# A change to a kernel

A Trainium2 kernel in Tile for eight cores. Each change is traced through the code before it is run; then its result is given, and at the end why.

## The inputs

From the reference program:

~~~python
D_MODEL = 1024
BATCH = 1
SEQ = 512
DEPTH = 2
D_MIX = D_MODEL
CHUNK = 128
A_GROUPS = 4
A_WIDTH = D_MIX // 4
A_HEAD = A_WIDTH // A_GROUPS
B_GROUPS = 4
B_WIDTH = D_MIX // 4
CONV_W = 3
C_HEADS = 4
C_WIDTH = D_MIX // 2
C_HEAD = C_WIDTH // C_HEADS
ROPE_BASE = 10000.0
D_PROJ = 2 * A_WIDTH + 3 * B_WIDTH + 4 * C_WIDTH
D_FF = 2816
MACARON = 0.5
EPS = 1e-6
kernel_name = "hybrid_gmlp_shortconv_retention_macaron"
_drawn_inputs = setup_float32
def setup_float32(seed: int = 0) -> dict:
    key = jax.random.key(0)
    ks = jax.random.split(key, 18)
    f32 = jnp.float32
    def w(k, shape, fan_in):
        return jax.random.normal(k, shape, f32) * (fan_in ** -0.5)
    def gain(k, shape):
        return 1.0 + 0.1 * jax.random.normal(k, shape, f32)
    return {
        "x": jax.random.normal(ks[0], (BATCH, SEQ, D_MODEL), f32),
        "ffn1_norm": gain(ks[1], (DEPTH, D_MODEL)),
        "ffn1_w_gate": w(ks[2], (DEPTH, D_MODEL, D_FF), D_MODEL),
        "ffn1_w_up": w(ks[3], (DEPTH, D_MODEL, D_FF), D_MODEL),
        "ffn1_w_down": w(ks[4], (DEPTH, D_FF, D_MODEL), D_FF),
        "mix_norm": gain(ks[5], (DEPTH, D_MODEL)),
        "w_in": w(ks[6], (DEPTH, D_MODEL, D_PROJ), D_MODEL),
        "gmlp_v_norm": gain(ks[7], (DEPTH, A_WIDTH)),
        "gmlp_w_s": w(ks[8], (DEPTH, A_GROUPS, CHUNK, CHUNK), CHUNK),
        "gmlp_b_s": 1.0 + 0.1 * jax.random.normal(ks[9], (DEPTH, A_GROUPS, CHUNK), f32),
        "conv_w": w(ks[10], (DEPTH, CONV_W, B_WIDTH), CONV_W),
        "ret_gn": gain(ks[11], (DEPTH, C_WIDTH)),
        "w_out": w(ks[12], (DEPTH, D_MIX, D_MODEL), D_MIX),
        "ffn2_norm": gain(ks[13], (DEPTH, D_MODEL)),
        "ffn2_w_gate": w(ks[14], (DEPTH, D_MODEL, D_FF), D_MODEL),
        "ffn2_w_up": w(ks[15], (DEPTH, D_MODEL, D_FF), D_MODEL),
        "ffn2_w_down": w(ks[16], (DEPTH, D_FF, D_MODEL), D_FF),
        "final_norm": gain(ks[17], (D_MODEL,)),
    }
def setup_float32(seed=0):
    import zlib
    import numpy as np
    out = dict(_drawn_inputs(seed))
    spreads = {}
    factors = {}
    for name, (base, spread) in spreads.items():
        noise = np.random.default_rng([zlib.crc32(name.encode()), seed]).standard_normal(out[name].shape)
        drawn = base * np.exp(spread * noise) if base else spread * noise
        out[name] = __import__('jax').numpy.asarray(drawn.astype(out[name].dtype))
    for name, factor in factors.items():
        out[name] = (out[name] * factor).astype(out[name].dtype)
    return out
def setup_inputs():
    return {k: jnp.asarray(v).astype(jnp.bfloat16) for k, v in setup_float32(0).items()}
~~~

## The kernel

This version passes the check below. Lines that stand in the diff are not repeated here, as marked.

~~~python
import math
import ml_dtypes
import numpy as np
import concourse.bass as bass
from concourse import mybir
BF = mybir.dt.bfloat16
F32 = mybir.dt.float32
ALU = mybir.AluOpType
ACT = mybir.ActivationFunctionType
SYNC = mybir.DependencyInfo(mybir.DependencyClass.Sync, mybir.DependencyReason.DATA)
NCORE = 8
S, D, FF = 512, 1024, 2816
FL = FF // NCORE
DEPTH = 2
NCH = 4
KT = D // 128
EPS = 1e-6
MT = [(0, 128), (128, 128), (256, 96)]
PW = 640
ALL8 = ("core_a", "core_b", "hbm")
def input_shard_spec():
    spec = {}
    for f in ("ffn1", "ffn2"):
        spec[f + "_w_gate"] = (None, None, ALL8)
        spec[f + "_w_up"] = (None, None, ALL8)
        spec[f + "_w_down"] = (None, ALL8, None)
    spec["w_in"] = (None, ALL8, None)
    return spec
def _const_bf16():
    ident = np.eye(128, dtype=np.float64)
    a = np.arange(16)
    sel = (np.arange(128)[:, None] % 16 == a[None, :]).astype(np.float64)
    shifts = []
    for i in range(2):
        m = np.zeros((128, 128))
        for t in range(128):
            s = t - 2 + i
            if s >= 0:
                m[s, t] = 1.0
        shifts.append(m)
    halos = []
    for i in range(2):
        m = np.zeros((128, 128))
        for t in range(128):
            s = t - 2 + i
            if s < 0:
                m[128 + s, t] = 1.0
        halos.append(m)
    half = 64
    inv = np.power(np.float32(10000.0), -np.arange(half, dtype=np.float32) / np.float32(half))
    ang = (np.arange(S, dtype=np.float32)[:, None] * inv[None, :]).astype(np.float64)
    cos = np.cos(ang).reshape(NCH, 128, half).transpose(1, 0, 2).reshape(128, NCH * half)
    sin = np.sin(ang).reshape(NCH, 128, half).transpose(1, 0, 2).reshape(128, NCH * half)
    cols = [ident, sel, 0.5 * sel, *shifts, *halos, np.ones((128, 1)), np.zeros((128, 1)), cos, sin]
    return np.ascontiguousarray(np.concatenate(cols, axis=1).astype(ml_dtypes.bfloat16))
def _const_f32():
    ident16 = np.zeros((128, 16))
    ident16[:16] = np.eye(16)
    ones = np.ones((128, 128))
    neghalf = np.full((128, 1), -0.5)
    return np.ascontiguousarray(np.concatenate([ident16, ones, neghalf], axis=1).astype(np.float32))
def _const_core():
    out = np.zeros((NCORE, 128, 132), dtype=np.float64)
    t = np.arange(128)
    for c in range(NCORE):
        h = c // 2
        lg = math.log1p(-(2.0 ** (-5.0 - h)))
        scale = 128.0 ** -0.5
        mask = (t[None, :] >= t[:, None]).astype(np.float64)
        out[c, :, 0:128] = mask * (scale * np.exp(-lg * (t + 1.0)))[:, None]
        out[c, :, 128] = scale * np.exp(lg * (127.0 - t))
        out[c, :, 129] = EPS / np.exp(2.0 * lg * (t + 1.0))
        out[c, :, 130] = np.exp(lg * 128.0)
        out[c, :, 131] = 4.0 * EPS
    return np.ascontiguousarray(out.astype(np.float32))
def kernel(tc, ins, outs):
    nc = tc.nc
    G = [list(range(NCORE))]
    pid = nc.sync.partition_id()
    hd = nc.sync.snap(pid // 2)
    odd = nc.sync.snap(pid % 2)
    pid_v = nc.vector.partition_id()
    cb_np, cf_np, cc_np = _const_bf16(), _const_f32(), _const_core()
    cb_d = nc.inline_tensor(cb_np, name="const_bf")
    cf_d = nc.inline_tensor(cf_np, name="const_f32")
    cc_d = nc.inline_tensor(cc_np, name="const_core")
    import contextlib
    with contextlib.ExitStack() as es:
# ... lines 89 to 98 stand in the diff
        o = 0
        ident = cb[:, 0:128]
        sel1 = cb[:, 128:144]
        selh = cb[:, 144:160]
        shift = [cb[:, 160:288], cb[:, 288:416], ident]
        halo = [cb[:, 416:544], cb[:, 544:672]]
        ones_b = cb[:, 672:673]
        cosv = cb[:, 674:674 + 256].rearrange("p (n f) -> p n f", n=NCH)
        sinv = cb[:, 930:930 + 256].rearrange("p (n f) -> p n f", n=NCH)
        ident16 = cf[0:16, 0:16]
        ones16 = cf[0:16, 16:144]
        neghalf = cf[:, 144:145]
        decay = cc[:, 0:128]
        zeta = cc[:, 128:129]
        epsc = cc[:, 129:130]
        gamc = cc[:, 130:131]
        eps4 = cc[:, 131:132]
        xs = [cst.tile([128, D], BF, name=f"xs{n}") for n in range(NCH)]
        nc.sync.dma_start(out=xs[0][:], in_=ins["x"][0, 0:128, :])
        nc.sync.dma_start(out=cb[:], in_=cb_d[:])
        nc.sync.dma_start(out=cf[:], in_=cf_d[:])
        gB = cst.tile([128, D], BF, name="gB")
        nc.sync.dma_start(out=gB[:], in_=ins["ffn1_norm"][0:1, :].to_broadcast([128, D]))
        warm = cst.tile([128, 1], F32, name="warm")
        nc.scalar.activation(warm[0:16, :], cf[0:16, 144:145], ACT.Silu)
        W = {}
        def ffn_tiles(l, f):
            W[l, f] = (
                wts.tile([128, KT, FL], BF, name=f"wg{l}{f}"),
                wts.tile([128, KT, FL], BF, name=f"wu{l}{f}"),
                wts.tile([128, 3, D], BF, name=f"wd{l}{f}"),
            )
        def ffn_loads(l, f):
            wg, wu, wd = W[l, f]
            out = []
            for nm, t in (("gate", wg), ("up", wu)):
                src = ins[f"{f}_w_{nm}"][l].rearrange("(k p) f -> p k f", p=128)
                for k in range(0, KT, 4):
                    out.append((t[:, k:k + 4, :], src[:, k:k + 4, :]))
            for j, (m0, mw) in enumerate(MT):
                out.append((wd[0:mw, j, :], ins[f"{f}_w_down"][l, m0:m0 + mw, :]))
            return out
        for l in range(DEPTH):
            for f in ("ffn1", "ffn2"):
                ffn_tiles(l, f)
        def emit_load(pair, after=None):
            d = nc.sync.dma_start(out=pair[0], in_=pair[1])
            if after is not None:
# ... lines 147 to 162 stand in the diff
            ins["mix_norm"][1], ins["ffn2_norm"][1], None,
        ]
        g8 = cst.tile([8, 6, 128], BF, name="g8")
        for i, s_ in enumerate(gsrc):
            src = ins["final_norm"][:] if s_ is None else s_
            nc.sync.dma_start(out=g8[:, i, :], in_=src.rearrange("(k p) -> k p", p=128))
        nc.sync.dma_start(out=cc[:], in_=cc_d[bass.ds(pid, 1)].rearrange("o p f -> (o p) f"))
        wraw = [None] * DEPTH
        wst = [None] * DEPTH
        win = [wts.tile([128, KT, PW], BF, name=f"win{l}") for l in range(DEPTH)]
        wout = [wts.tile([128, D], BF, name=f"wout{l}") for l in range(DEPTH)]
        wsn = [cst.tile([128, 128], BF, name=f"wsn{l}") for l in range(DEPTH)]
        wsT = [cst.tile([128, 128], BF, name=f"wsT{l}") for l in range(DEPTH)]
        bsc = [cst.tile([128, 1], BF, name=f"bsc{l}") for l in range(DEPTH)]
        bsh = [cst.tile([128, 1], F32, name=f"bsh{l}") for l in range(DEPTH)]
        vgB = [cst.tile([128, 32], BF, name=f"vgB{l}") for l in range(DEPTH)]
        cwB = [cst.tile([128, 3, 32], BF, name=f"cwB{l}") for l in range(DEPTH)]
        gnB = [cst.tile([128, 64], BF, name=f"gnB{l}") for l in range(DEPTH)]
        def mix_small_loads(l, after=None):
            def ld(o_, i_):
                emit_load((o_, i_), after)
            ld(wout[l][0:32, :], ins["w_out"][l, bass.ds(pid * 32, 32), :])
            ld(wout[l][32:64, :], ins["w_out"][l, bass.ds(pid * 32 + 256, 32), :])
            ld(wout[l][64:128, :], ins["w_out"][l, bass.ds(pid * 64 + 512, 64), :])
            ld(wsn[l][:], ins["gmlp_w_s"][l, bass.ds(hd, 1)].rearrange("o t s -> (o t) s"))
            ld(bsc[l][:], ins["gmlp_b_s"][l, bass.ds(hd, 1)].rearrange("o (t u) -> (o t) u", u=1))
            ld(vgB[l][:], ins["gmlp_v_norm"][l:l + 1, bass.ds(pid * 32, 32)].to_broadcast([128, 32]))
            ld(gnB[l][:], ins["ret_gn"][l:l + 1, bass.ds(pid * 64, 64)].to_broadcast([128, 64]))
# ... lines 191 to 197 stand in the diff
            nc.gpsimd.affine_select(
                out=wsT[l][:], in_=tmp[:], pattern=[[1, 128]], compare_op=ALU.is_ge,
                fill=0.0, base=0, channel_multiplier=-1,
            )
            nc.vector.tensor_scalar(bsh[l][:], bsc[l][:], 0.5, None, ALU.mult)
        def mix_win_load(l, after=None):
            wraw[l] = wts.tile([128, 3328], BF, name="wraw")
# ... lines 205 to 215 stand in the diff
                for s_ in range(2):
                    cp(dst[:, :, s_, :], src)
            vsrc = r[:, 2304:2816].rearrange("p (h s f) -> p h s f", s=2, f=64)
            for s_ in range(2):
                dst = t[:, :, 256 + 64 * s_:320 + 64 * s_].rearrange("p (h s) f -> p h s f", s=2)
                cp(dst[:, :, 0, :], vsrc[:, :, s_, :])
                cp(dst[:, :, 1, :], vsrc[:, :, 1 - s_, :])
            cp(t[:, :, 384:448], r[:, 2816:3328].rearrange("p (c f) -> p c f", c=8))
            cp(t[:, :, 448:480], r[:, 0:256].rearrange("p (c f) -> p c f", c=8))
            asrc = r[:, 256:512].rearrange("p (h s f) -> p h s f", s=2, f=32)
            for s_ in range(2):
                dst = t[:, :, 480 + 32 * s_:512 + 32 * s_].rearrange("p (h s) f -> p h s f", s=2)
                cp(dst[:, :, 0, :], asrc[:, :, s_, :])
                cp(dst[:, :, 1, :], asrc[:, :, 1 - s_, :])
# ... lines 230 to 238 stand in the diff
            tc.collective(
                replica_groups=G,
                shared_outs=[t[:] for t in recv + xTg + fin + win],
                sems=NS,
            )
        )
        sem_i = [0]
        def exchange(out_ap, in_ap, **kw):
            s_ = coll.sems[sem_i[0]]
# ... lines 248 to 329 stand in the diff
            nc.vector.tensor_tensor(t2[:], qk[:], sn.unsqueeze(1).to_broadcast([128, 4, 64]), ALU.mult)
            rot = act.tile([128, 2, 2, 64], BF, name="rot")
            t1v = t1[:].rearrange("p (q h) f -> p q h f", h=2)
# ... lines 333 to 387 stand in the diff
            nc.vector.scalar_tensor_tensor(z2[:], th[:], 1.0, ab[:, 0:96], ALU.add, ALU.mult)
            st2 = act.tile([128, 6], F32, name="st2")
            mv2 = act.tile([128, 2], F32, name="mv2")
            nc.vector.bn_stats(st2[:], z2[:, 32:96])
            nc.vector.bn_aggr(mv2[:], st2[:])
            ve2 = act.tile([128, 1], F32, name="ve2")
            nc.vector.tensor_scalar(ve2[:], mv2[:, 1:2], 4.0 * EPS, None, ALU.add)
            ra = act.tile([128, 1], F32, name="ra")
# ... lines 396 to 423 stand in the diff
                if j == 0:
# ... lines 425 to 439 stand in the diff
            nc.scalar.activation(sq[:], xr[:], ACT.Square)
# ... lines 441 to 446 stand in the diff
            ms = act.tile([16, 1], F32, name="ms2")
# ... lines 448 to 512 stand in the diff
~~~

## The check

Each version is built for the chip and then run in the instruction-level simulator with its race detector on. The run must end, and the outputs must be finite and agree with the reference within bounds. A version can fail by a data race, a semaphore race, a deadlock, NaN or inf, wrong values, a read of memory that it has not written, or a refusal by the build. The simulator fills memory that was never written with NaN and refuses most reads of bytes that still belong to an earlier tile. Tile gives a tile its slot at its first write; tiles of one tag take their slots in the order in which the code first writes them, while other ready work may be reordered; a deadlock over slots is found when the kernel is built. The race detector takes semaphore waits and drains, with what follows from them, as order. Queue order serves between TensorE's matmuls and transposes, except in the row-tile case below; on another engine it does not order a compute instruction's write after an earlier compute instruction's read, whatever the distance. It also counts as data races, when nothing orders them, two engines on one PSUM bank and 32-partition quadrant, reads included; two matmuls from different row tiles of one tiling mode into one bank and quadrant; and two Pool instructions in which different Q7 cores both read or both write the same 16 partitions, the cores being counted from each operand's start partition. A wait on an engine's compute instruction covers its earlier compute instructions. Most reads of SBUF or PSUM bytes last written under another tensor's name are refused, padding included.

## Change 1, to the kernel above

~~~diff
--- before.py
+++ after.py
@@ -89,10 +89,16 @@
         cst = es.enter_context(tc.sbuf_pool(name="cst", bufs=1))
         wts = es.enter_context(tc.sbuf_pool(name="wts", bufs=1))
         xch = es.enter_context(tc.sbuf_pool(name="xch", bufs=1))
-        act = es.enter_context(tc.sbuf_pool(name="act", bufs=2))
-        pmm = es.enter_context(tc.psum_pool(name="pmm", bufs=4))
+        xrp = es.enter_context(tc.sbuf_pool(name="xrp", bufs=2))
+        big = es.enter_context(tc.sbuf_pool(name="big", bufs=2))
+        act = es.enter_context(tc.sbuf_pool(name="act", bufs=3))
+        pmm = es.enter_context(tc.psum_pool(name="pmm", bufs=3))
         pdn = es.enter_context(tc.psum_pool(name="pdn", bufs=2))
-        psm = es.enter_context(tc.psum_pool(name="psm", bufs=2))
+        pss = es.enter_context(tc.psum_pool(name="pss", bufs=1))
+        pmx = es.enter_context(tc.psum_pool(name="pmx", bufs=1))
+        ptp = es.enter_context(tc.psum_pool(name="ptp", bufs=1))
+        EN = mybir.EngineType
+        es.enter_context(tc.manual_schedule(engines={EN.PE, EN.Activation, EN.DVE, EN.Pool}))
         cb = cst.tile([128, cb_np.shape[1]], BF, name="cb")
         cf = cst.tile([128, cf_np.shape[1]], F32, name="cf")
         cc = cst.tile([128, 132], F32, name="cc")
@@ -147,16 +153,15 @@
                 tc.add_manual_dep(d.ins, after.ins.name, SYNC, reason="pace")
             return d
         first = ffn_loads(0, "ffn1")
-        for p_ in first[:2]:
+        def load_x(n):
+            nc.sync.dma_start(out=xs[n][:], in_=ins["x"][0, n * 128:(n + 1) * 128, :])
+        for p_ in first[:4]:
             emit_load(p_)
-        for n in range(1, 2):
-            nc.sync.dma_start(out=xs[n][:], in_=ins["x"][0, n * 128:(n + 1) * 128, :])
-        for p_ in first[2:4]:
+        load_x(1)
+        for p_ in first[4:]:
             emit_load(p_)
         for n in range(2, NCH):
-            nc.sync.dma_start(out=xs[n][:], in_=ins["x"][0, n * 128:(n + 1) * 128, :])
-        for p_ in first[4:]:
-            emit_load(p_)
+            load_x(n)
         gT = cst.tile([128, 6, KT], BF, name="gT")
         gsrc = [
             ins["mix_norm"][0], ins["ffn2_norm"][0], ins["ffn1_norm"][1],
@@ -191,7 +196,7 @@
             for i in range(3):
                 ld(cwB[l][:, i, :], ins["conv_w"][l, i:i + 1, bass.ds(pid * 32, 32)].to_broadcast([128, 32]))
         def mix_small_prep(l):
-            pt = psm.tile([128, 128], BF, name="pt", tag="sm")
+            pt = ptp.tile([128, 128], BF, name="pt", tag="tp")
             nc.tensor.transpose(pt[:], wsn[l][:], ident)
             tmp = act.tile([128, 128], BF, name="wstmp")
             nc.scalar.mul(tmp[:], pt[:], 0.5)
@@ -205,11 +210,12 @@
             wst[l] = wts.tile([128, NCORE, PW], BF, name="wst")
             for j in range(2):
                 emit_load((wraw[l][:, j * 1664:(j + 1) * 1664], ins["w_in"][l, :, j * 1664:(j + 1) * 1664]), after)
-        def mix_win_stage(l):
+        def mix_win_stage_parts(l):
             r, t = wraw[l], wst[l]
             eng = nc.gpsimd
+            parts = []
             def cp(o_, i_):
-                eng.tensor_copy(o_, i_)
+                parts.append(lambda: eng.tensor_copy(o_, i_))
             for j, base in ((0, 1280), (128, 1792)):
                 src = r[:, base:base + 512].rearrange("p (h f) -> p h f", h=4)
                 dst = t[:, :, j:j + 128].rearrange("p (h s) f -> p h s f", s=2)
@@ -230,9 +236,10 @@
             for j in range(3):
                 cp(t[:, :, 544 + 32 * j:576 + 32 * j],
                    r[:, 512 + 256 * j:768 + 256 * j].rearrange("p (c f) -> p c f", c=8))
+            return parts
         recv = [xch.tile([128, D], BF, name=f"recv{n}") for n in range(NCH)]
         xTg = [xch.tile([128, NCORE, KT, 16], BF, name=f"xTg{n}") for n in range(NCH)]
-        fin = [xch.tile([128, D], BF, name=f"fin{n}") for n in range(NCH)]
+        fin = xs
         NBLK = 3 * DEPTH
         NS = 2 * NCH * NBLK + DEPTH
         coll = es.enter_context(
@@ -248,82 +255,154 @@
             sem_i[0] += 1
             inc = coll.remote_dma_broadcast_einops(out_ap, in_ap, remote_sem=s_, **kw)
             coll.wait_inc(s_, inc, acquire=[out_ap])
+        now = [0.0]
+        tasks = []
+        locks = set()
+        last_mm = [None]
+        def spawn(gen, ready, lock=None, prio=0):
+            tasks.append([ready, len(tasks), gen, lock])
+        def run_segment(t):
+            tasks.remove(t)
+            _, order, gen, lock = t
+            if lock is not None:
+                locks.add(lock)
+            try:
+                dur, delay, nlock = next(gen)
+            except StopIteration:
+                return
+            now[0] += dur
+            tasks.append([now[0] + delay, order, gen, nlock])
+        def drain_ready(until=None):
+            while True:
+                lim = now[0] if until is None else until
+                c = [t for t in tasks if t[0] <= lim and not (t[3] is not None and t[3] in locks)]
+                if not c:
+                    if until is not None:
+                        now[0] = max(now[0], until)
+                    return
+                t = min(c, key=lambda q: (q[0], q[1]))
+                now[0] = max(now[0], t[0])
+                run_segment(t)
+        def main(dur):
+            now[0] += dur
+            drain_ready()
         xT0 = [xch.tile([128, KT, 128], BF, name=f"xT0{n}") for n in range(NCH)]
         xres = [None] * NCH
         selown = cst.tile([128, 16], BF, name="selown")
         nc.vector.tensor_copy(selown[:], cb[:, bass.ds(pid_v * 16, 16)])
+        xready = {}
         def init_chunk(n):
-            junk = act.tile([128, D], BF, name="junk")
+            junk = big.tile([128, D], BF, name="junk", tag="ini0")
             ss = act.tile([128, 1], F32, name="ss")
             nc.scalar.activation(junk[:], xs[n][:], ACT.Square, accum_out=ss[:])
+            xg = big.tile([128, D], BF, name="xg0")
+            nc.vector.tensor_tensor(xg[:], xs[n][:], gB[:], ALU.mult)
             ms = act.tile([128, 1], F32, name="ms")
             nc.vector.tensor_scalar(ms[:], ss[:], 1.0 / D, EPS, ALU.mult, ALU.add)
             rs = act.tile([128, 1], F32, name="rs")
             nc.gpsimd.tensor_tensor(rs[:], ms[:], neghalf, ALU.pow)
-            xn = act.tile([128, D], BF, name="xn0")
-            nc.vector.scalar_tensor_tensor(xn[:], xs[n][:], rs[:], gB[:], ALU.mult, ALU.mult)
+            yield 0.0, 2.2, None
+            xn = big.tile([128, D], BF, name="xn0")
+            nc.vector.tensor_scalar(xn[:], xg[:], rs[:], None, ALU.mult)
+            yield 0.0, 0.5, None
             pt = pmm.tile([128, KT, 128], BF, name="pt0", tag="mm")
             for k in range(KT):
                 nc.tensor.transpose(pt[:, k, :], xn[:, k * 128:(k + 1) * 128], ident)
             nc.scalar.copy(xT0[n][:, 0:4, :], pt[:, 0:4, :])
             nc.vector.tensor_copy(xT0[n][:, 4:8, :], pt[:, 4:8, :])
+            yield 0.5, 0.6, None
+            xready[0, n] = now[0]
         def init_res(n):
-            pr = psm.tile([128, 128], F32, name="pr", tag="sm")
+            pr = pss.tile([128, 160], F32, name="ps", tag="ss")
             for k in range(KT):
                 nc.tensor.matmul(pr[:, k * 16:(k + 1) * 16], xs[n][:, k * 128:(k + 1) * 128], selown[:],
                                  start=True, stop=True)
-            t = act.tile([128, 128], F32, name=f"xres{n}")
-            nc.vector.tensor_copy(t[:], pr[:])
+            t = xrp.tile([128, 128], F32, name=f"xres{n}")
+            nc.vector.tensor_copy(t[:], pr[:, 0:128])
             xres[n] = t
+            locks.discard("S")
+            yield 0.2, 0.0, None
+        def gains():
+            pgt = ptp.tile([128, 6, KT], BF, name="pgt", tag="tp")
+            for i in range(6):
+                nc.tensor.transpose(pgt[:, i, :], g8[:, i, :], ident[0:8, 0:8])
+            nc.vector.tensor_copy(gT[:], pgt[:])
+            yield 0.2, 0.0, None
         def xT_k(b, n, k):
             if b == 0:
                 return xT0[n][:, k, :]
             return xTg[n][:, :, k, :]
+        def send_partial(b, n, ob):
+            exchange(recv[n][:], ob[:], rearrange="R (S a) f -> S (R a) f")
+            spawn(reduce_norm(b, n), now[0] + 1.5, "S")
         def ffn(b, n, l, f):
             wg, wu, wd = W[l, f]
             pg = pmm.tile([128, 3, 128], F32, name="pg", tag="mm")
+            for j, (m0, mw) in enumerate(MT):
+                for k in range(KT):
+                    last_mm[0] = nc.tensor.matmul(pg[0:mw, j, :], wg[:, k, m0:m0 + mw], xT_k(b, n, k),
+                                                  start=(k == 0), stop=(k == KT - 1))
+                if j == 2:
+                    sg = act.tile([128, 3, 128], BF, name="sg")
+                    nc.scalar.activation(sg[:, 0:2, :], pg[:, 0:2, :], ACT.Silu)
+                    nc.scalar.activation(sg[0:96, 2, :], pg[0:96, 2, :], ACT.Silu)
+                main(0.45)
             pu = pmm.tile([128, 3, 128], F32, name="pu", tag="mm")
-            mark = None
-            for t, w in ((pg, wg), (pu, wu)):
-                for j, (m0, mw) in enumerate(MT):
-                    for k in range(KT):
-                        mm = nc.tensor.matmul(t[0:mw, j, :], w[:, k, m0:m0 + mw], xT_k(b, n, k),
-                                              start=(k == 0), stop=(k == KT - 1))
-                        if mark is None:
-                            mark = mm
-            sg = act.tile([128, 3, 128], BF, name="sg")
-            nc.scalar.activation(sg[:, 0:2, :], pg[:, 0:2, :], ACT.Silu)
-            nc.scalar.activation(sg[0:96, 2, :], pg[0:96, 2, :], ACT.Silu)
+            for j, (m0, mw) in enumerate(MT):
+                for k in range(KT):
+                    last_mm[0] = nc.tensor.matmul(pu[0:mw, j, :], wu[:, k, m0:m0 + mw], xT_k(b, n, k),
+                                                  start=(k == 0), stop=(k == KT - 1))
+                if j < 2:
+                    main(0.45)
+            now[0] += 0.45
+            spawn(ffn_down(b, n, sg, pu, wd), now[0] - 1.0)
+            drain_ready()
+        def ffn_down(b, n, sg, pu, wd):
             h = act.tile([128, 3, 128], BF, name="h")
             nc.vector.tensor_tensor(h[:, 0:2, :], sg[:, 0:2, :], pu[:, 0:2, :], ALU.mult)
             nc.vector.tensor_tensor(h[0:96, 2, :], sg[0:96, 2, :], pu[0:96, 2, :], ALU.mult)
-            ob = act.tile([128, D], BF, name="ob")
+            yield 0.0, 1.0, None
+            ob = big.tile([128, D], BF, name="ob")
             for j in range(2):
                 pd = pdn.tile([128, 512], F32, name="pd", tag="dn")
                 for kk, (m0, mw) in enumerate(MT):
-                    nc.tensor.matmul(pd[:], h[0:mw, kk, :], wd[0:mw, kk, j * 512:(j + 1) * 512],
-                                     start=(kk == 0), stop=(kk == 2))
+                    last_mm[0] = nc.tensor.matmul(pd[:], h[0:mw, kk, :], wd[0:mw, kk, j * 512:(j + 1) * 512],
+                                                  start=(kk == 0), stop=(kk == 2))
                 if j == 0:
                     nc.vector.tensor_copy(ob[:, 0:512], pd[:])
                 else:
                     nc.scalar.copy(ob[:, 512:1024], pd[:])
-            exchange(recv[n][:], ob[:], rearrange="R (S a) f -> S (R a) f")
-            return mark
+            yield 1.3, 0.6, None
+            send_partial(b, n, ob)
         state = {}
         def mixer(b, n, l):
             pa = pmm.tile([128, 448], F32, name="pa", tag="mm")
+            lhs = [xTg[n][:].rearrange("p R k r -> p (R k r)").rearrange("p (r k) -> p r k", k=KT)[:, :, k]
+                   for k in range(KT)]
+            for k in range(KT):
+                last_mm[0] = nc.tensor.matmul(pa[:], lhs[k], win[l][:, k, 0:448], start=(k == 0), stop=(k == KT - 1))
+                if k % 2 == 1 and k < KT - 1:
+                    main(0.38)
+            now[0] += 0.38
+            spawn(mix_ret(b, n, l, pa), now[0] - 1.0)
+            drain_ready()
             pb = pmm.tile([128, 192], F32, name="pb", tag="mm")
-            mark = None
             for k in range(KT):
-                lhs = xTg[n][:].rearrange("p R k r -> p (R k r)").rearrange("p (r k) -> p r k", k=KT)[:, :, k]
-                mm = nc.tensor.matmul(pa[:], lhs, win[l][:, k, 0:448], start=(k == 0), stop=(k == KT - 1))
-                mark = mark or mm
-                nc.tensor.matmul(pb[:], lhs, win[l][:, k, 448:640], start=(k == 0), stop=(k == KT - 1))
+                last_mm[0] = nc.tensor.matmul(pb[:], lhs[k], win[l][:, k, 448:640], start=(k == 0), stop=(k == KT - 1))
+            now[0] += 0.64
+            spawn(mix_ab(b, n, l, pb), now[0] - 1.0)
+            drain_ready()
+        def mix_ret(b, n, l, pa):
             y = act.tile([128, 128], BF, name="y")
+            state["y", n] = y
             cs = cosv[:, n, :]
             sn = sinv[:, n, :]
             qk = act.tile([128, 4, 64], BF, name="qk")
             nc.scalar.copy(qk[:], pa[:, 0:256].rearrange("p (a f) -> p a f", f=64))
+            vb = act.tile([128, 128], BF, name="vb")
+            nc.scalar.copy(vb[:], pa[:, 256:384])
+            sgg = act.tile([128, 64], BF, name="sgg")
+            nc.scalar.activation(sgg[:], pa[:, 384:448], ACT.Silu)
             t1 = act.tile([128, 4, 64], BF, name="t1")
             t2 = act.tile([128, 4, 64], BF, name="t2")
             nc.vector.tensor_tensor(t1[:], qk[:], cs.unsqueeze(1).to_broadcast([128, 4, 64]), ALU.mult)
@@ -333,55 +412,67 @@
             t2v = t2[:].rearrange("p (q h) f -> p q h f", h=2)
             nc.vector.tensor_tensor(rot[:, :, 0, :], t1v[:, :, 0, :], t2v[:, :, 1, :], ALU.subtract)
             nc.vector.tensor_tensor(rot[:, :, 1, :], t1v[:, :, 1, :], t2v[:, :, 0, :], ALU.add)
-            pT = pmm.tile([128, 2, 128], BF, name="pT", tag="mm")
+            if n < NCH - 1:
+                vz = act.tile([128, 128], BF, name="vz")
+                nc.vector.tensor_scalar(vz[:], vb[:], zeta, None, ALU.mult)
+            sg2 = act.tile([128, 64], BF, name="sg2")
+            nc.gpsimd.tensor_tensor(sg2[:], sgg[:], gnB[l][:], ALU.mult)
+            yield 0.0, 2.3, None
+            pT = ptp.tile([128, 2, 128], BF, name="pT", tag="tp")
             for q in range(2):
                 nc.tensor.transpose(pT[:, q, :], rot[:, q, :, :], ident)
             qkT = act.tile([128, 2, 128], BF, name="qkT")
             nc.scalar.copy(qkT[:], pT[:])
-            vb = act.tile([128, 128], BF, name="vb")
-            nc.scalar.copy(vb[:], pa[:, 256:384])
-            sgg = act.tile([128, 64], BF, name="sgg")
-            nc.scalar.activation(sgg[:], pa[:, 384:448], ACT.Silu)
-            nc.gpsimd.tensor_tensor(sgg[:], sgg[:], gnB[l][:], ALU.mult)
-            psc = psm.tile([128, 128], F32, name="psc", tag="sm")
-            nc.tensor.matmul(psc[:], qkT[:, 1, :], qkT[:, 0, :], start=True, stop=True)
+            yield 0.12, 0.6, "mx"
+            mx = pmx.tile([128, 448], F32, name="mx", tag="mx")
+            state["mx", n] = mx
+            nc.tensor.matmul(mx[:, 0:128], qkT[:, 1, :], qkT[:, 0, :], start=True, stop=True)
             scm = act.tile([128, 128], BF, name="scm")
-            nc.vector.tensor_tensor(scm[:], psc[:], decay, ALU.mult)
-            pr = psm.tile([128, 128], F32, name="pret", tag="sm")
-            nc.tensor.matmul(pr[:], scm[:], vb[:], start=True, stop=(n == 0))
+            nc.vector.tensor_tensor(scm[:], mx[:, 0:128], decay, ALU.mult)
+            yield 0.06, 0.5, None
+            pr = mx[:, 128:256]
+            nc.tensor.matmul(pr, scm[:], vb[:], start=True, stop=(n == 0))
             if n > 0:
-                nc.tensor.matmul(pr[:], qkT[:, 0, :], state["bf"][:], start=False, stop=True)
+                nc.tensor.matmul(pr, qkT[:, 0, :], state["bf"][:], start=False, stop=True)
             if n < NCH - 1:
-                vz = act.tile([128, 128], BF, name="vz")
-                nc.vector.tensor_scalar(vz[:], vb[:], zeta, None, ALU.mult)
-                pk = pmm.tile([128, 128], F32, name="pk", tag="mm")
-                nc.tensor.matmul(pk[:], rot[:, 1, :, :], vz[:], start=True, stop=True)
-                sf = act.tile([128, 128], F32, name="sf")
-                if n == 0:
-                    nc.vector.tensor_copy(sf[:], pk[:])
-                else:
-                    nc.vector.scalar_tensor_tensor(sf[:], state["f"][:], gamc, pk[:], ALU.mult, ALU.add)
-                sb_ = act.tile([128, 128], BF, name="sbf")
-                nc.scalar.copy(sb_[:], sf[:])
-                state["f"], state["bf"] = sf, sb_
+                nc.tensor.matmul(mx[:, 256:384], rot[:, 1, :, :], vz[:], start=True, stop=True)
             st = act.tile([128, 6], F32, name="st")
             mv = act.tile([128, 2], F32, name="mv")
-            nc.vector.bn_stats(st[:], pr[:])
+            nc.vector.bn_stats(st[:], pr)
             nc.vector.bn_aggr(mv[:], st[:])
             ve = act.tile([128, 1], F32, name="ve")
             nc.vector.tensor_scalar(ve[:], mv[:, 1:2], epsc, None, ALU.add)
             rc = act.tile([128, 1], F32, name="rc")
             nc.gpsimd.tensor_tensor(rc[:], ve[:], neghalf, ALU.pow)
             yt = act.tile([128, 64], F32, name="yt")
-            nc.vector.scalar_tensor_tensor(yt[:], pr[:, 0:64], mv[:, 0:1], sgg[:], ALU.subtract, ALU.mult)
+            nc.vector.scalar_tensor_tensor(yt[:], mx[:, 128:192], mv[:, 0:1], sg2[:], ALU.subtract, ALU.mult)
+            if n < NCH - 1:
+                sf = act.tile([128, 128], F32, name="sf")
+                if n == 0:
+                    nc.vector.tensor_copy(sf[:], mx[:, 256:384])
+                else:
+                    nc.vector.scalar_tensor_tensor(sf[:], state["f"][:], gamc, mx[:, 256:384], ALU.mult, ALU.add)
+                sb_ = act.tile([128, 128], BF, name="sbf")
+                nc.scalar.copy(sb_[:], sf[:])
+                state["f"], state["bf"] = sf, sb_
+            yield 0.2, 1.7, None
+            nc.vector.tensor_scalar(y[:, 64:128], yt[:], rc[:], None, ALU.mult)
+            state["yc", n] = True
+            finish_mix(b, n, l)
+        def mix_ab(b, n, l, pb):
             ab = act.tile([128, 192], BF, name="ab")
             nc.scalar.copy(ab[:], pb[:])
             x2 = act.tile([128, 96], BF, name="x2")
             nc.scalar.activation(x2[:], pb[:, 0:96], ACT.Square)
+            z = act.tile([128, 32], BF, name="z")
+            nc.vector.tensor_tensor(z[:], ab[:, 128:160], ab[:, 160:192], ALU.mult)
             t3 = act.tile([128, 96], BF, name="t3")
             nc.vector.tensor_scalar(t3[:], x2[:], 0.044715, 1.0, ALU.mult, ALU.add)
             t4 = act.tile([128, 96], BF, name="t4")
             nc.vector.tensor_tensor(t4[:], t3[:], ab[:, 0:96], ALU.mult)
+            z3 = act.tile([128, 3, 32], BF, name="z3")
+            nc.vector.tensor_tensor(z3[:], z[:].unsqueeze(1).to_broadcast([128, 3, 32]), cwB[l][:], ALU.mult)
+            yield 0.0, 2.2, None
             th = act.tile([128, 96], BF, name="th")
             nc.scalar.activation(th[:], t4[:], ACT.Tanh, scale=math.sqrt(2.0 / math.pi))
             z2 = act.tile([128, 96], F32, name="z2")
@@ -396,28 +487,39 @@
             nc.gpsimd.tensor_tensor(ra[:], ve2[:], neghalf, ALU.pow)
             vn = act.tile([128, 32], F32, name="vn")
             nc.vector.scalar_tensor_tensor(vn[:], z2[:, 32:64], mv2[:, 0:1], vgB[l][:], ALU.subtract, ALU.mult)
+            yield 0.0, 1.9, None
+            while ("mx", n) not in state:
+                yield 0.0, 0.1, None
+            mx = state["mx", n]
             vnb = act.tile([128, 32], BF, name="vnb")
             nc.vector.tensor_scalar(vnb[:], vn[:], ra[:], None, ALU.mult)
-            psv = psm.tile([128, 64], F32, name="psv", tag="sm")
-            nc.tensor.matmul(psv[:, 0:32], wsT[l][:], vnb[:], start=True, stop=True)
-            z = act.tile([128, 32], BF, name="z")
-            nc.vector.tensor_tensor(z[:], ab[:, 128:160], ab[:, 160:192], ALU.mult)
-            z3 = act.tile([128, 3, 32], BF, name="z3")
-            nc.vector.tensor_tensor(z3[:], z[:].unsqueeze(1).to_broadcast([128, 3, 32]), cwB[l][:], ALU.mult)
+            nc.tensor.matmul(mx[:, 384:416], wsT[l][:], vnb[:], start=True, stop=True)
             terms = [(shift[i], z3[:, i, :]) for i in range(3)]
             if n > 0:
                 terms += [(halo[i], state["z3"][:, i, :]) for i in range(2)]
             for i, (m_, v_) in enumerate(terms):
-                nc.tensor.matmul(psv[:, 32:64], m_, v_, start=(i == 0), stop=(i == len(terms) - 1))
+                nc.tensor.matmul(mx[:, 416:448], m_, v_, start=(i == 0), stop=(i == len(terms) - 1))
             state["z3"] = z3
-            nc.vector.scalar_tensor_tensor(y[:, 0:32], psv[:, 0:32], bsh[l][:], z2[:, 0:32], ALU.add, ALU.mult)
-            nc.vector.tensor_tensor(y[:, 32:64], psv[:, 32:64], ab[:, 96:128], ALU.mult)
-            nc.vector.tensor_scalar(y[:, 64:128], yt[:], rc[:], None, ALU.mult)
-            pyT = psm.tile([128, 128], BF, name="pyT", tag="sm")
+            y = state["y", n]
+            nc.vector.scalar_tensor_tensor(y[:, 0:32], mx[:, 384:416], bsh[l][:], z2[:, 0:32], ALU.add, ALU.mult)
+            nc.vector.tensor_tensor(y[:, 32:64], mx[:, 416:448], ab[:, 96:128], ALU.mult)
+            yield 0.2, 0.3, None
+            state["yab", n] = True
+            finish_mix(b, n, l)
+        def finish_mix(b, n, l):
+            if not (state.get(("yc", n)) and state.get(("yab", n))):
+                return
+            locks.discard("mx")
+            for k_ in ("yc", "yab", "mx"):
+                del state[k_, n]
+            spawn(mix_out(b, n, l, state["y", n]), now[0] + 0.3)
+        def mix_out(b, n, l, y):
+            pyT = ptp.tile([128, 128], BF, name="pyT", tag="tp")
             nc.tensor.transpose(pyT[:], y[:], ident)
             yT = act.tile([128, 128], BF, name="yT")
             nc.vector.tensor_copy(yT[:], pyT[:])
-            ob = act.tile([128, D], BF, name="ob")
+            yield 0.06, 0.4, None
+            ob = big.tile([128, D], BF, name="ob")
             for j in range(2):
                 pd = pdn.tile([128, 512], F32, name="pd", tag="dn")
                 nc.tensor.matmul(pd[:], yT[:], wout[l][:, j * 512:(j + 1) * 512], start=True, stop=True)
@@ -425,15 +527,15 @@
                     nc.vector.tensor_copy(ob[:, 0:512], pd[:])
                 else:
                     nc.scalar.copy(ob[:, 512:1024], pd[:])
-            exchange(recv[n][:], ob[:], rearrange="R (S a) f -> S (R a) f")
-            return mark
+            yield 0.43, 0.6, None
+            send_partial(b, n, ob)
         def reduce_norm(b, n):
             sel = sel1 if b % 3 == 1 else selh
-            ps = psm.tile([128, 160], F32, name="ps", tag="sm")
+            ps = pss.tile([128, 160], F32, name="ps", tag="ss")
             for k in range(KT):
                 nc.tensor.matmul(ps[:, k * 16:(k + 1) * 16], recv[n][:, k * 128:(k + 1) * 128], sel,
                                  start=True, stop=True)
-            xr = act.tile([128, 128], F32, name=f"xres{n}")
+            xr = xrp.tile([128, 128], F32, name=f"xres{n}")
             nc.vector.tensor_tensor(xr[:], ps[:, 0:128], xres[n][:], ALU.add)
             xres[n] = xr
             sq = act.tile([128, 128], BF, name="sq")
@@ -441,6 +543,7 @@
             xg = act.tile([128, KT, 16], F32, name="xg")
             nc.gpsimd.tensor_tensor(xg[:], xr[:].rearrange("p (k r) -> p k r", r=16),
                                     gT[:, b, :].unsqueeze(2).to_broadcast([128, KT, 16]), ALU.mult)
+            yield 0.2, 0.9, None
             for k in range(KT):
                 nc.tensor.matmul(ps[0:16, 128:129], sq[:, k * 16:(k + 1) * 16], ones_b,
                                  start=(k == 0), stop=(k == KT - 1))
@@ -448,65 +551,70 @@
             nc.vector.tensor_scalar(ms[:], ps[0:16, 128:129], 1.0 / D, EPS, ALU.mult, ALU.add)
             rs = act.tile([16, 1], F32, name="rs2")
             nc.gpsimd.tensor_tensor(rs[:], ms[:], neghalf[0:16, :], ALU.pow)
+            yield 0.1, 1.2, None
             dg = act.tile([16, 16], F32, name="dg")
             nc.vector.tensor_scalar(dg[:], ident16, rs[:], None, ALU.mult)
+            yield 0.0, 0.25, None
             nc.tensor.matmul(ps[:, 144:160], ones16, dg[:], start=True, stop=True)
             xn = act.tile([128, KT, 16], BF, name="xn")
             xo = xn[:]
             if b % 3 == 0:
                 xo = xn[:].rearrange("p k r -> p (k r)").rearrange("p (r k) -> p k r", k=KT)
             nc.vector.tensor_tensor(xo, xg[:], ps[:, 144:160].unsqueeze(1).to_broadcast([128, KT, 16]), ALU.mult)
+            locks.discard("S")
             if b < NBLK - 1:
+                yield 0.05, 0.5, None
                 exchange(xTg[n][:], xn[:], repeat="R p k r -> S p R k r")
+                xready[b + 1, n] = now[0] + 1.6
                 return
+            yield 0.05, 0.3, None
             pf = pmm.tile([16, D], BF, name="pf", tag="mm")
             for k in range(KT):
                 nc.tensor.transpose(pf[:, k * 128:(k + 1) * 128], xn[:, k, :], ident)
-            fo = act.tile([16, D], BF, name="fo")
+            fo = big.tile([16, D], BF, name="fo", tag="ini0")
             nc.scalar.copy(fo[:, 0:512], pf[:, 0:512])
             nc.vector.tensor_copy(fo[:, 512:1024], pf[:, 512:1024])
+            yield 0.4, 0.6, None
             exchange(fin[n][:], fo[:], repeat="R a f -> S (R a) f")
             nc.sync.dma_start(out=outs[0][0, n * 128:(n + 1) * 128, :], in_=fin[n][:])
-        for n in range(NCH):
-            init_chunk(n)
-        pgt = psm.tile([128, 6, KT], BF, name="pgt", tag="sm")
-        for i in range(6):
-            nc.tensor.transpose(pgt[:, i, :], g8[:, i, :], ident[0:8, 0:8])
-        nc.vector.tensor_copy(gT[:], pgt[:])
+        def win_task(l):
+            for fn in mix_win_stage_parts(l):
+                fn()
+                yield 0.0, 0.6, None
+            exchange(win[l][:], wst[l][:], rearrange="R p S c -> S p R c")
+            mix_small_prep(l)
+        def load_task(pieces, gap):
+            for p_ in pieces:
+                p_(last_mm[0])
+                yield 0.0, gap, None
         mix_win_load(0)
         mix_small_loads(0)
-        mix_win_stage(0)
         for n in range(NCH):
-            init_res(n)
-        pending = {}
-        for j, p_ in enumerate(ffn_loads(0, "ffn2")):
-            pending.setdefault(1 + j // 2, []).append(p_)
-        for j, p_ in enumerate(ffn_loads(1, "ffn1")):
-            pending.setdefault(6 + j // 2, []).append(p_)
-        for j, p_ in enumerate(ffn_loads(1, "ffn2")):
-            pending.setdefault(12 + j // 2, []).append(p_)
-        step = 0
+            spawn(init_chunk(n), [3.0, 8.5, 12.0, 13.0][n])
+        spawn(gains(), 12.0)
+        for n in range(NCH):
+            spawn(init_res(n), [7.0, 11.0, 14.5, 15.0][n], "S")
+        spawn(win_task(0), 19.0)
+        def ld(p_):
+            return lambda mm: emit_load(p_, mm)
+        later = [ld(p_) for p_ in ffn_loads(0, "ffn2")]
+        later += [lambda mm: mix_win_load(1, mm), lambda mm: mix_small_loads(1, mm)]
+        later += [ld(p_) for p_ in ffn_loads(1, "ffn1")]
+        later += [ld(p_) for p_ in ffn_loads(1, "ffn2")]
+        spawn(load_task(later, 2.6), 22.0)
+        spawn(win_task(1), 48.0)
         for b in range(NBLK):
             l, w = divmod(b, 3)
             for n in range(NCH):
+                while (b, n) not in xready or xready[b, n] > now[0]:
+                    t_ = [t[0] for t in tasks if not (t[3] is not None and t[3] in locks)]
+                    nxt = min(t_) if t_ else now[0]
+                    if (b, n) in xready:
+                        nxt = min(nxt, xready[b, n])
+                    drain_ready(max(nxt, now[0]))
                 if w == 1:
-                    mark = mixer(b, n, l)
+                    mixer(b, n, l)
                 else:
-                    mark = ffn(b, n, l, "ffn1" if w == 0 else "ffn2")
-                for p_ in pending.get(step, []):
-                    emit_load(p_, mark)
-                if step == 0:
-                    exchange(win[0][:], wst[0][:], rearrange="R p S c -> S p R c")
-                    mix_small_prep(0)
-                if step == 4:
-                    mix_win_load(1, mark)
-                    mix_small_loads(1, mark)
-                    mix_win_stage(1)
-                if step == 7:
-                    exchange(win[1][:], wst[1][:], rearrange="R p S c -> S p R c")
-                    mix_small_prep(1)
-                if step >= 1:
-                    pb_, pn_ = divmod(step - 1, NCH)
-                    reduce_norm(pb_, pn_)
-                step += 1
-        reduce_norm(NBLK - 1, NCH - 1)
+                    ffn(b, n, l, "ffn1" if w == 0 else "ffn2")
+        while tasks:
+            drain_ready(min(t[0] for t in tasks if not (t[3] is not None and t[3] in locks)))
~~~

### Trace

1. Hunks in order.
- Pools: `act` goes to 3 bufs. New `xrp` and `big` have 2 each. PSUM becomes pmm 3, pdn 2, pss 1, pmx 1, ptp 1. `manual_schedule` fixes the order of PE, Activation, DVE and Pool.
- Loads of `first` and `xs` are reordered.
- `mix_small_prep`: `pt` moves to tag "tp".
- `mix_win_stage` becomes a list of lambdas.
- `fin = xs`.
- A Python clock (`now`, `tasks`, `locks`) now decides emission order.
- init, ffn, mixer and reduce_norm become generators. `psc`, `pret`, `pk` and `psv` become columns of one `mx` tile.
- The main loop waits on `xready`. The window exchange moves into `win_task`, and loads move into `load_task`.

2. PSUM space. 3+2+1+1+1 = 8 banks, and the Trainium skill's PSUM page gives 8 per partition. `pt0` is 8·128·2 = 2048 B, `pg` is 1536 B and `mx` is 1792 B, so each takes one bank. This fits.

3. Do accumulation groups in `mx` clear one another? The PSUM page says `first_mm` clears the bits of the whole bank in the quadrants written. The pair on `pr` is adjacent in one segment. `mx[:, 256:384]` starts after it, and the terms on `mx[:, 416:448]` are consecutive in one segment. No group stays open across a `yield`, and the lock "mx" keeps chunk n+1 out until `locks.discard("mx")`. Sums are kept.

4. Do the lambdas bind late? `def cp(o_, i_)` makes a fresh scope per call, so each lambda keeps its own `o_` and `i_`. Closed. The part count is 4 (two bases, two `s_`) + 4 (vsrc) + 1 + 1 + 4 (asrc) + 3 = 17.

5. Is `fin = xs` safe? A peer's send into `xs[n]` follows `reduce_norm(5, n)`, which needs partials from every core. Those rest on xT0 (after the `xs` reads on ACT and DVE). `init_res` on PE feeds `xres[n]` through DVE, which also comes before the owner's sends. The name is the same tile, so no foreign name is read. The chain orders it.

6. Do one-slot tags deadlock? `pT`, `pgt`, `pt` and `pyT` are each written and read out within one segment. `ps` spans segments under lock "S", and `init_res` takes the same lock. In tag "mm", `pa`, `pg` and `pu` get their readers emitted by the `drain_ready()` right after, before the slot turns over. No cycle.

7. Who writes `win[0]` before `mixer(1, 0, 0)` reads it? The reader is `nc.tensor.matmul(pa[:], lhs[k], win[l][:, k, 0:448], ...)`. The only printed writer is `exchange(win[l][:], wst[l][:], ...)` at the end of `win_task`, after 17 trips of `yield 0.0, 0.6, None`. It was previously emitted at `step == 0`, before any mixer. The main loop's guard is `while (b, n) not in xready or xready[b, n] > now[0]`, which says nothing about `win`. The clock must therefore be run by hand.

8. Clock, block 0, chunk 0. init_chunk(0) starts at 3.0, then runs at 5.2, at 5.7 (duration 0.5, now 6.2) and at 6.8, giving xready[0,0] = 6.8. ffn(0,0) adds 6·0.45 plus init_res at 0.2, so now = 9.7. ffn_down's first segment runs at once, and its second is due at 10.7.

9. Chunk 1. The loop drains: ffn_down second segment (1.3, now 12.0), init_res(1) and gains (now 12.4), init_chunk(1) transposes (now 13.0). The partial of chunk 0 is sent and reduce_norm(0,0) is spawned for 14.5. xready[0,1] = 13.6. ffn(0,1) then runs with init_chunk(2), init_chunk(3) and four segments of reduce_norm(0,0) interleaved, and ends at about 17.85. init_res(3), freed by lock "S", brings it to 18.05.

10. Chunk 2. At 18.5 reduce_norm(0,0) emits its exchange and sets xready[1,0] = 18.5 + 1.6 = 20.1. At 18.95 ffn_down(0,1) takes 1.3 (20.25), and then `win_task(0)`, ready at 19.0, emits part 1. Its next ready time is 20.85. Parts 2 and 3 go out at 21.15 and 22.05.

11. Chunk 3 starts at 22.05. Parts 4 and 5 go out around 23.15 and 24.45, part 6 near 25.45 and part 7 near 26.35. ffn(0,3) ends near 26.4.

12. Block 1, chunk 0. `(1, 0)` is in `xready` with 20.1, which is below 26.4, so the `while` does not run and `mixer(1, 0, 0)` is called. Only 7 of 17 parts are out. Could rounding in this hand run change that? Even with no lag at all, the exchange comes no sooner than 19.0 + 17·0.6 = 29.2. The margin is at least 2.8, and in the traced run ten parts are still missing.

13. The first two matmuls on `pa`, k = 0 and 1, are emitted with no drain before them, so they read `win[0][:, 0, 0:448]` while no instruction emitted so far writes it. PE order is fixed by `manual_schedule`. A dependency found from access history cannot point at a write not yet traced, so no wait on the exchange can arise. At best, the later exchange is held behind these reads. `shared_outs=[... + win]` names the tile, but no line emitted before these reads fills it.

14. Could a peer's send fill it anyway? Every core runs the same emission order, and each core's own share is staged by Pool copies emitted afterwards. Nothing in the printed lines makes PE wait for the peers' sends.

15. Do the small tensors have the same fault? `wsT[0]` and `bsh[0]` are written in `mix_small_prep(0)`, called after that same exchange, and read in the last segment of mix_ab(0), about four units after its start near 29. That is close, but secondary to step 13.

16. Remaining places. `wraw` has one slot. `mix_win_load(1)` is the eighth piece of `load_task`, no earlier than 22 + 7·2.6 = 40.2, after `win_task(0)` has ended and most likely before `win_task(1)` at 48. z3 has three slots; z3 of chunk 3 comes after the use of z3 of chunk 0 by a thin but positive margin, since mixer 3 waits for its own xready. Semaphores: 48 exchanges plus 2 for win equals NS = 50.

17. Weighing. The read of `win[0]` ahead of its only writer holds on every schedule, because emission order is fixed in Python. The simulator fills unwritten memory with NaN, so either the read itself is flagged or NaN follows through `pa`. The former is met first. The forecast is a read of memory never written, with NaN as the second possibility.

Verdict before the run: it reads memory that it has not written, or goes out of bounds (chance of passing: 6 in 100).

### Result

The version read memory that it had not written, or went out of bounds.

~~~text
concourse.bass_interp.WorkerFailure: Worker process crashed during simulation: 1 (exit code 1), 2 (exit code 1), 3 (exit code 1), 4 (exit code 1), 5 (exit code 1), 6 (exit code 1)
Worker 1 raised RuntimeError: Attempt to read data for sbuf tensor win0_178 (id: 29) accessed memory that's uninitialized
(The other workers' errors are in this exception's `raised`, and on stderr.)
~~~

## Trying a fix

Steps 7 and 12 found this. `win0_178` is tile `win0`, whose only printed writer closes `win_task(0)`; the main loop checks `xready` alone. A repair can hold `mixer` until `win_task(l)` has ended, which also covers `wsT` and `bsh` from step 15, for both layers.

~~~diff
--- before.py
+++ after.py
@@ -292,4 +292,5 @@
         nc.vector.tensor_copy(selown[:], cb[:, bass.ds(pid_v * 16, 16)])
         xready = {}
+        winready = set()
         def init_chunk(n):
             junk = big.tile([128, D], BF, name="junk", tag="ini0")
@@ -584,4 +585,5 @@
             exchange(win[l][:], wst[l][:], rearrange="R p S c -> S p R c")
             mix_small_prep(l)
+            winready.add(l)
         def load_task(pieces, gap):
             for p_ in pieces:
@@ -607,4 +609,6 @@
             l, w = divmod(b, 3)
             for n in range(NCH):
+                while w == 1 and l not in winready:
+                    drain_ready(max(now[0], min(t[0] for t in tasks if not (t[3] is not None and t[3] in locks))))
                 while (b, n) not in xready or xready[b, n] > now[0]:
                     t_ = [t[0] for t in tasks if not (t[3] is not None and t[3] in locks)]
~~~

The exchange and `mix_small_prep(0)` are now emitted before the first mixer matmul, near 33.5 on the Python clock. `win_task` carries no lock, so the new loop always has a task to advance. The risk is `z3`: mixers now run back to back, yet chunk 1 reads the first `z3` about 1.8 units before chunk 3 writes its slot. `wraw` turns over after 40.2. A hidden race or slot fault remains possible. Chance of passing: 77 in 100.

The patched version passed the check.

The run confirms that holding `mixer` behind `winready` ends the uninitialized read and that no deadlock or `z3` fault follows; the patched version was not run on a chip. It cures the fault. It gives up starting mixer work while `win_task(0)` is still copying, and its `mix_small_prep` comes first too. The forecast's "near 33.5" is early: with the 1.3 of `ffn_down(0, 3)` and the segments of reduce_norm counted in, the exchange is emitted at about 34.05 on the Python clock. Spawning `win_task(0)` earlier than 19.0 would bring the exchange forward on that clock; without the guard, the order would rest on the clock's numbers alone.

## Why change 1 failed

The deciding rule is that of `wait_inc`: here it holds no engine, and this core's later reads and writes of the `acquire=` buffer wait for the count. Matmuls earlier in the emission order get no wait. The kernel before the change emitted the exchange under `if step == 0:`, ahead of the first mixer at step 4. A chip would multiply whatever SBUF held, by the code's order; not run.

The trace in hindsight. Steps 7 to 13 decided it, with the clock that they run by hand.

Step 6 is false in "`pa`, `pg` and `pu` get their readers emitted by the `drain_ready()` right after": the Silu reads of `pg` stand in `ffn` itself, under `if j == 2`. Step 15's "last segment of mix_ab(0)" is off: the reads of `wsT` and `bsh` stand in the segment before the last; the last one only sets `state["yab", n]` and calls `finish_mix`.

Step 1 is false in "init, ffn, mixer and reduce_norm become generators" as to two of them: `ffn` and `mixer` have no `yield` and stay plain functions that spawn generators. Step 13 gives one slice for two matmuls: k = 1 reads `win[0][:, 1, 0:448]`. Seven parts are out when the mixer starts and ten are missing. Step 14 says the Pool copies are emitted afterwards, but seven of them are already out; the other ten and the send come later.

Step 16's "most likely before `win_task(1)`" was a guess. Its reason for `z3`, that mixer 3 waits for its own `xready`, does not carry over to the patched version, where the mixer starts later; the forecast recounts that margin. Step 15's doubt about `wsT` was not reached by the failing run. The patched version lacks it, since `winready.add(l)` follows `mix_small_prep(l)`. It keeps `fin = xs` and the `mx` columns, and passed.

To carry over. When a change moves a buffer's exchange into a task emitted by an estimated clock, check whether the reader's start condition waits for that buffer's writer; where it does not, run the clock to the first reader.
